# A change to a kernel

A Trainium2 kernel in raw Bass. Each change is traced through the code before it is run; then its result is given, and at the end why.

## The inputs

From the reference program:

~~~python
D_MODEL = 1024
BATCH = 1
SEQ = 256
DEPTH = 1
DEC_BATCH = 8
DEC_SEQ = 1
PAST_LEN = 2048
PAGE_SIZE = 128
POOL_WIDTH = D_MODEL // 2
POOL_GROUPS = 4
POOL_GROUP_DIM = POOL_WIDTH // POOL_GROUPS
POOL_WINDOWS = (2, 4, 8, 16)
POOL_HIST = max(POOL_WINDOWS) - 1
MLSTM_WIDTH = D_MODEL - POOL_WIDTH
MLSTM_HEADS = 4
HEAD_DIM = MLSTM_WIDTH // MLSTM_HEADS
CHUNK = 128
MIX_WIDTH = POOL_WIDTH + MLSTM_WIDTH
IN_COLS = POOL_WIDTH + 4 * MLSTM_WIDTH + 2 * MLSTM_HEADS
N_EXPERTS = 32
TOP_K = 4
D_FF = D_MODEL
SWIGLU_ALPHA = 1.702
SWIGLU_LIMIT = 7.0
MOE_BLOCK = 128
PLE_DIM = 256
DN_ALPHA = (2 * DEPTH) ** 0.25
DN_BETA = (8 * DEPTH) ** -0.25
LN_EPS = 1e-5
F32 = jnp.float32
kernel_name = 'hybrid_pool_mlstm_moe_deepnorm_step'
_drawn_inputs = setup_inputs
def setup_inputs(seed: int = 0) -> dict:
    key = jax.random.key(seed)
    ks = jax.random.split(key, 27)
    def nrm(k, shape, s):
        return s * jax.random.normal(k, shape, F32)
    H, dh = MLSTM_HEADS, HEAD_DIM
    return {
        'x_prompt': nrm(ks[0], (BATCH, SEQ, D_MODEL), 1.0),
        'x_sample': nrm(ks[1], (DEC_BATCH, DEC_SEQ, D_MODEL), 1.0),
        'state_pool': nrm(ks[2], (DEPTH, DEC_BATCH, POOL_HIST, POOL_WIDTH), 1.0),
        'state_mlstm_C': nrm(ks[3], (DEPTH, DEC_BATCH, H, dh, dh), 0.1),
        'state_mlstm_n': nrm(ks[4], (DEPTH, DEC_BATCH, H, dh), 0.1),
        'state_mlstm_m': nrm(ks[5], (DEPTH, DEC_BATCH, H), 0.5),
        'p_prompt': nrm(ks[6], (DEPTH, BATCH, SEQ, PLE_DIM), 1.0),
        'p_sample': nrm(ks[7], (DEPTH, DEC_BATCH, DEC_SEQ, PLE_DIM), 1.0),
        'w_in': nrm(ks[8], (DEPTH, D_MODEL, IN_COLS), D_MODEL ** -0.5),
        'b_i': nrm(ks[9], (DEPTH, H), 0.1),
        'b_f': jax.random.uniform(ks[10], (DEPTH, H), F32, 3.0, 6.0),
        'w_pool': nrm(ks[11], (DEPTH, POOL_GROUPS, POOL_GROUP_DIM, POOL_GROUP_DIM), POOL_GROUP_DIM ** -0.5),
        'pool_scale': 1.0 + nrm(ks[12], (DEPTH, POOL_WIDTH), 0.1),
        'mh_g': 1.0 + nrm(ks[13], (DEPTH, MLSTM_WIDTH), 0.1),
        'w_out': nrm(ks[14], (DEPTH, MIX_WIDTH, D_MODEL), DN_BETA * MIX_WIDTH ** -0.5),
        'ln1_g': 1.0 + nrm(ks[15], (DEPTH, D_MODEL), 0.1),
        'ln1_b': nrm(ks[16], (DEPTH, D_MODEL), 0.02),
        'w_router': nrm(ks[17], (DEPTH, D_MODEL, N_EXPERTS), D_MODEL ** -0.5),
        'b_router': nrm(ks[18], (DEPTH, N_EXPERTS), 0.01),
        'w_mlp1': nrm(ks[19], (DEPTH, N_EXPERTS, D_MODEL, 2 * D_FF), D_MODEL ** -0.5),
        'b_mlp1': nrm(ks[20], (DEPTH, N_EXPERTS, 2 * D_FF), 0.02),
        'w_mlp2': nrm(ks[21], (DEPTH, N_EXPERTS, D_FF, D_MODEL), DN_BETA * D_FF ** -0.5),
        'b_mlp2': nrm(ks[22], (DEPTH, N_EXPERTS, D_MODEL), 0.02),
        'ln2_g': 1.0 + nrm(ks[23], (DEPTH, D_MODEL), 0.1),
        'ln2_b': nrm(ks[24], (DEPTH, D_MODEL), 0.02),
        'w_ple': nrm(ks[25], (DEPTH, PLE_DIM, D_MODEL), DN_BETA * PLE_DIM ** -0.5),
        'w_ple_gate': nrm(ks[26], (DEPTH, D_MODEL, D_MODEL), D_MODEL ** -0.5),
    }
def setup_inputs(seed=0):
    import zlib
    import numpy as np
    out = dict(_drawn_inputs(seed))
    spreads = {}
    factors = {'b_router': 3.347, 'b_mlp1': 8.0, 'b_mlp2': 6.29, 'ln2_b': 2.974}
    for name, (base, spread) in spreads.items():
        noise = np.random.default_rng([zlib.crc32(name.encode()), seed]).standard_normal(out[name].shape)
        drawn = base * np.exp(spread * noise) if base else spread * noise
        out[name] = __import__('jax').numpy.asarray(drawn.astype(out[name].dtype))
    for name, factor in factors.items():
        out[name] = (out[name] * factor).astype(out[name].dtype)
    return out
~~~

## The kernel

This version passes the check below. Parts that the changes do not touch are left out, as marked.

~~~python
from contextlib import ExitStack
import numpy as np
import concourse.bass as bass
from concourse import mybir
F32 = mybir.dt.float32
BF16 = mybir.dt.bfloat16
I32 = mybir.dt.int32
U32 = mybir.dt.uint32
ALU = mybir.AluOpType
ACT = mybir.ActivationFunctionType
AX = mybir.AxisListType
P = 128
D = 1024
KD = D // P
SEQ = 256
SAMPLES = 8
TOK = SEQ + SAMPLES
# ... lines 18 to 23 left out
EXPERTS = 32
# ... lines 25 to 27 left out
BLOCK = 64
PASSES = -(-TOK // BLOCK)
STEP = 4
TABLE = PASSES * EXPERTS + 2 * STEP
GTABLE = TABLE + 1
FAR = 16384.0
ALPHA = 2.0 ** 0.25
# ... lines 35 to 37 left out
SLOTS = 16
SLOT = 2048
# ... lines 40 to 45 left out
C_ID, C_CAUSAL, C_BEFORE, C_ONES, C_SLOT = 0, 128, 256, 384, 512
# ... lines 47 to 51 left out
C_EPS = C_BLK + PASSES
# ... lines 53 to 79 left out
def build(nc, consts, x_prompt, x_sample, state_pool, state_C, state_n, state_m, p_prompt, p_sample,
# ... lines 81 to 84 left out
    with ExitStack() as ctx:
# ... lines 86 to 88 left out
        def sem(name):
            if name not in sems:
                sems[name] = ctx.enter_context(nc.semaphore(name))
            return sems[name]
        ctx.enter_context(nc.allow_non_contiguous_dma(reason="gate columns and small states"))
        ring = sb("ring", [P, SLOTS, SLOT])
        cst = sb("cst", [P, C_END])
        xreg = sb("xreg", [P, 3 * D])
        lnreg = sb("lnreg", [P, 2 * D])
        proj = sb("proj", [P, TILES, TOK])
# ... lines 99 to 109 left out
        stat = sb("stat", [P, 64])
# ... lines 111 to 113 left out
        ident = cst[:, C_ID:C_ID + P]
        ones = cst[:, C_ONES:C_ONES + P]
        eps = cst[:, C_EPS:C_EPS + 1]
        xtok = xreg[:, :].rearrange("p (c d) -> p c d", c=3)
# ... lines 118 to 121 left out
        vweighted = lnreg[:, 1024:1536].rearrange("p (h d) -> p h d", h=HEADS)
        CT = lnreg[:, 1536:2048].rearrange("p (h d) -> p h d", h=HEADS)
        softp = lnreg[0:HEADS, 0:256]
        logf = lnreg[0:HEADS, 256:512]
        cumf = lnreg[0:HEADS, 512:768]
        runmax = lnreg[0:HEADS, 768:1024]
        rows = lnreg[0:HEADS, 1024:1024 + 7 * P].rearrange("h (q t) -> h q t", q=7)
# ... lines 129 to 154 left out
        s_gate = stat[0:STATES, 0:2]
        s_col = [stat[0:STATES, 2 + i:3 + i] for i in range(14)]
        (S_M0, S_LF, S_INTER, S_M, S_NM, S_DW, S_SC, S_EMT, S_QK, S_NQ, S_DEN, S_R, S_T, S_RSTD) = range(14)
        s_bn = stat[0:STATES, 16:22]
        s_mv = stat[0:STATES, 22:24]
        h_bn = sb("h_bn", [P, HEADS, 6])
        h_mv = stat[:, 30:38].rearrange("p (h m) -> p h m", h=HEADS)
        h_rstd = stat[:, 38:42]
        ln_bn = stat[:, 42:54]
        row_bn = [ln_bn, h_bn[:, 0:2, :].rearrange("p h s -> p (h s)"), h_bn[:, 2:4, :].rearrange("p h s -> p (h s)")]
        row_mv = [stat[:, 30 + 2 * c:32 + 2 * c] for c in range(3)]
        row_rstd = [stat[:, 38 + c:39 + c] for c in range(3)]
        ln2_cols = small[:, 126:142].rearrange("p (s k) -> p s k", s=2)
        ln1_cols = small[:, 142:158].rearrange("p (s k) -> p s k", s=2)
        ln1_shift = [stat[:, 58 + c:59 + c] for c in range(3)]
# ... lines 170 to 180 left out
        def slots(s, n, width):
            return ring[:, s:s + n, :].rearrange("p s f -> p (s f)")[:, 0:width]
# ... lines 183 to 185 left out
        bsrc = ring[0:3 * EXPERTS, 14:16, :].rearrange("p s f -> p (s f)")[:, 0:3 * FF]
        moe = proj[:, :, :].rearrange("p t n -> p (t n)")
        off = [0]
        def part(n):
            off[0] += n
            return moe[:, off[0] - n:off[0]]
# ... lines 192 to 203 left out
        gate_table = part(3 * GTABLE).rearrange("p (c n) -> p c n", c=3)
        assert off[0] <= T_O * TOK
        onehot = part(3 * BLOCK).rearrange("p (c s) -> p c s", c=3)
        places = part(3 * 2 * EXPERTS).rearrange("p (c r e) -> p c r e", c=3, r=2)
        xgT = part(512).rearrange("p (q h s) -> p q h s", q=4, h=2)
        glu_at = off[0]
# ... lines 210 to 212 left out
        act_out = part(512)
        assert off[0] <= TILES * TOK
        sample_row = moe[0:SAMPLES, glu_at:glu_at + D]
        early_wple = moe[:, glu_at + 512:glu_at + 512 + 2 * D].rearrange("p (k n) -> p k n", k=2)
        assert glu_at + 512 + 2 * D <= TILES * TOK
        early_p = hist_mix[:, 512:1024].rearrange("p (i k) -> p i k", i=2)
        early_pT = moe[:, glu_at - 512:glu_at - 512 + 2 * (P + SAMPLES)].rearrange("p (k n) -> p k n", k=2)
        mix_flat = mixT[:, :, :].rearrange("p k n -> p (k n)")
        eout = mix_flat[:, 0:512]
        hotT = mix_flat[:, 512:512 + 2 * TOK].rearrange("p (b t) -> p b t", b=2)
        combine_in = mix_flat[:, 0:512 + 2 * TOK]
        embedded_rows = mix_flat[:, 1088:1088 + D]
        embedded_samples = hist_mix[:, 768:1024]
# ... lines 226 to 235 left out
        total = xT[:, :, :].rearrange("p k n -> p (k n)")[:, 0:2 * D].rearrange("p (c d) -> p c d", c=2)
        x2T = ring[:, 13:15, :].rearrange("p s f -> p (s f)")[:, 0:KD * TOK].rearrange("p (k n) -> p k n", k=KD)
# ... lines 238 to 250 left out
        def pair_place(slot):
            return ring[:, slot:slot + 2, :].rearrange("p s f -> p (s f)")
        def gate_out(c):
            return ring[:, 10 + c, 0:D]
        def final(c, n):
            return total[0:n, c, :] if c < 2 else xtok[0:n, 2, :]
        LAST_BANKS = {0: (bank[7], bank[4]), 1: (bank[2], bank[3]), 2: (bank[5], bank[0])}
        P_BANK = bank[1][:, 0:2 * P]
# ... lines 259 to 267 left out
        before = [2 if s < 4 else 1 if s < 10 else 0 for s in range(SLOTS)]
        @block.sync
        def _(sp):
            for c, (t0, n) in enumerate(CHUNKS):
                src = x_prompt[0, t0:t0 + n, :] if c < 2 else x_sample[:, 0, :]
                sp.dma_start(xtok[0:n, c, :], src).then_inc(sem(f"x_in{c}"), 16)
            def load_block(b):
                col = COLUMNS_IN[b]
                for half in range(2):
                    s = 2 * b + half
                    sp.dma_start(ring[:, s, :].rearrange("p (k n) -> p k n", k=4),
# ... lines 279 to 303 left out
            for i, src in enumerate((ln1_g, ln1_b)):
# ... lines 305 to 307 left out
            def load_w_out(s):
                sp.wait_ge(sem("tile_ps"), 4 * (s // 2) + 4)
                sp.dma_start(ring[:, s, :].rearrange("p (k n) -> p k n", k=2),
# ... lines 311 to 317 left out
            sp.dma_start(qb, q_row.partition_broadcast(P)).then_inc(sem("cq_in"), 16)
# ... lines 319 to 324 left out
            sp.dma_start(kb, k_row.partition_broadcast(P)).then_inc(sem("kb_in"), 16)
# ... lines 326 to 336 left out
            for c in range(2):
                sp.dma_start(xtok[:, c, :], x_prompt[0, c * P:(c + 1) * P, :]).then_inc(sem("x_again"), 16)
            sp.dma_start(xtok[0:SAMPLES, 2, :], x_sample[:, 0, :]).then_inc(sem("x_again"), 16)
# ... lines 340 to 342 left out
            sp.dma_start(early_p[:, 0, :], p_prompt[0, 0, P:2 * P, :]).then_inc(sem("p_in"), 16)
            sp.dma_start(early_p[0:SAMPLES, 1, :], p_sample[0, :, 0, :]).then_inc(sem("p_in"), 16)
            sp.wait_ge(sem("Cnew_done"), 1)
            load_next(10)
# ... lines 347 to 355 stand in the diff
            load_next(6)
            sp.wait_ge(sem("mix_ps"), 5)
            for n in range(12, SLOTS, 2):
# ... lines 359 to 370 left out
            npass = sp.value_load(extra[0:1, 0:1], min_val=0, max_val=PASSES - 1) + 1
            with sp.If(npass > 1):
                with sp.Fori(1, npass) as b:
# ... lines 374 to 376 left out
            used = npass * (EXPERTS * UNITS)
# ... lines 378 to 380 left out
            sp.dma_start(ring[:, 5, 0:PLE], p_prompt[0, 0, 0:P, :]).then_inc(sem("p_in"), 16)
            sp.dma_start(ring[:, 4, :].rearrange("p (k n) -> p k n", k=2),
                         w_ple[0].rearrange("(k p) n -> p k n", p=P)).then_inc(sem("ple_in"), 16)
            wait_slot(7)
            for i in range(4):
                if 6 + i == 8:
                    wait_slot(9)
                sp.dma_start(ring[:, 6 + i, :].rearrange("p (k n) -> p k n", k=2),
                             w_ple_gate[0, 256 * i:256 * i + 256, :].rearrange("(k p) n -> p k n", p=P))\
                  .then_inc(sem(f"pgate_in{i}"), 16)
            for i, src in enumerate((ln2_g, ln2_b)):
                sp.dma_start(lnreg[:, D * i:D * i + D], src.partition_broadcast(P).rearrange("p o d -> p (o d)"))\
# ... lines 393 to 405 left out
        def _(pe):
            pe.wait_ge(sem("ident_in"), 16)
            for g in range(6):
# ... lines 409 to 412 left out
                for k in range(4):
                    last = pe.transpose(bank[g][:, k * P:k * P + n],
                                        xtok[0:n, c, (4 * half + k) * P:(4 * half + k + 1) * P], ident[0:n, 0:n])
                last.then_inc(sem("xT_ps"), 1)
            pe.wait_ge(sem("xT_done"), 6)
            def project(t):
# ... lines 419 to 422 left out
                for k in range(KD):
# ... lines 424 to 426 left out
                    w = ring[:, s, :].rearrange("p (k n) -> p k n", k=4)
# ... lines 428 to 430 left out
            def turn_tokens(dst, first_tile, c):
                for h in range(HEADS):
                    last = pe.transpose(dst[:, h * P:(h + 1) * P], proj[:, first_tile + h, c * P:(c + 1) * P], ident)
# ... lines 434 to 442 left out
            def values(c, dst, dden):
                for h in range(HEADS):
                    pe.matmul(dst[:, h * P:(h + 1) * P], decayed[:, c, h, :], vtok[:, c, h, :], start=True, stop=True)
# ... lines 446 to 448 left out
            def memory(c, dst, dn):
# ... lines 450 to 492 left out
            def sample_rows(i):
# ... lines 494 to 498 left out
                pe.transpose(bank[6][0:STATES, i * HD:(i + 1) * HD], scol[:, i, :], ident).then_inc(sem("srow_ps"), 1)
# ... lines 500 to 563 left out
            last.then_inc(sem("cfin_ps"), 1)
# ... lines 565 to 608 left out
            pe.transpose(bank[7][0:STATES, 0:P], scq, ident).then_inc(sem("scq_ps"), 1)
# ... lines 610 to 613 left out
            for h in range(HEADS):
                pe.transpose(bank[4][:, h * P:(h + 1) * P], CT[:, h, :], ident)
            pe.transpose(bank[3][0:HEADS, 0:P], nstate, ident).then_inc(sem("cfin_ps"), 1)
            pe.wait_ge(sem("sample_heads"), 2)
            pe.transpose(bank[7][:, P:P + STATES], srow[:, SY, :], ident[0:STATES, 0:STATES])\
              .then_inc(sem("scq_ps"), 1)
            pe.wait_ge(sem("hT_done"), 2)
            pe.wait_ge(sem("p_in"), 32)
            for i, n in ((0, P), (1, SAMPLES)):
                for k in range(2):
                    last = pe.transpose(bank[6][:, 256 * k + P * i:256 * k + P * i + n],
                                        early_p[0:n, i, k * P:(k + 1) * P], ident[0:n, 0:n])
            last.then_inc(sem("pT_ps"), 1)
            pe.wait_ge(sem("shT_done"), 1)
            pe.wait_ge(sem("cfin_done"), 3)
            for k in range(KD):
                w = ring[:, k // 2, :].rearrange("p (k n) -> p k n", k=2)
# ... lines 631 to 648 left out
            def early_embedding(half, ks):
                for k in ks:
                    last = pe.matmul(EMBED_BANKS[1][half][:, :], early_pT[:, k, 0:P],
                                     early_wple[:, k, 512 * half:512 * half + 512], start=(k == 0), stop=(k == 1))
                if ks[-1] == 1:
                    last.then_inc(sem("ple_ps"), 1)
            pe.wait_ge(sem("ple_in"), 16)
            for k in range(2):
                for q in range(4):
                    last = pe.matmul(EMBED_BANKS[2][0][32 * q:32 * q + SAMPLES, 0:256], early_pT[:, k, P:P + SAMPLES],
                                     early_wple[:, k, 256 * q:256 * q + 256], start=(k == 0), stop=(k == 1))
            last.then_inc(sem("ple_ps"), 1)
# ... lines 661 to 673 left out
            count_places(0, (2, 1))
            count_places(2, (1,))
            logit_rows(2)
# ... lines 677 to 683 stand in the diff
                        last = pe.matmul(bank[2][BLOCK * h:BLOCK * (h + 1), :], onehot[0:m, c, 0:BLOCK],
                                         xtok[0:m, c, 512 * h:512 * h + 512], start=(c == 0), stop=(c == 2))
                last.then_inc(sem("gathered"), 1)
            def turn_places():
                pe.wait_ge(sem("passes_ready"), 1)
                for c, (t0, n) in enumerate(CHUNKS):
                    last = pe.transpose(bank[3][0:2 * EXPERTS, t0:t0 + n],
                                        places[0:n, c].rearrange("p r e -> p (r e)"), ident[0:n, 0:n])
# ... lines 692 to 695 left out
            def combine(c, buffer, banks=(bank[7], bank[4])):
                if c < 2:
                    for h in range(2):
                        half = slice(BLOCK * h, BLOCK * (h + 1))
                        last = pe.matmul(banks[h][:, :], hotT[half, buffer, c * P:(c + 1) * P], eout[half, :],
                                         start=True, stop=True)
                else:
                    for q in range(4):
                        for h in range(2):
                            half = slice(BLOCK * h, BLOCK * (h + 1))
                            last = pe.matmul(banks[h][32 * q:32 * q + SAMPLES, 0:P], hotT[half, buffer, SEQ:TOK],
                                             eout[half, q * P:(q + 1) * P], start=True, stop=True)
                last.then_inc(sem("comb_ps"), 1)
            def turn_gathered():
                for q in range(4):
                    last = pe.transpose(bank[6][:, q * P:(q + 1) * P], xg_of_pairs[:, q // 2, q % 2, :], ident)
                last.then_inc(sem("xgT_ps"), 1)
            def expert(n, j):
                i4 = n - j
                pe.wait_ge(sem("xgT_done"), n + 1)
                pe.wait_ge(sem("h_read"), n * 2 + 1)
                for t in range(2):
                    for q in range(2):
                        col = FF * t + 512 * q
                        pe.matmul(bank[q][BLOCK * t:BLOCK * (t + 1), :], sel[:, j % 2, 0:BLOCK],
                                  bias_parts[:, col:col + 512], start=True, stop=False)
                for k in range(KD):
                    u = UNITS * j + k
# ... lines 724 to 730 stand in the diff
                            col = FF * t + 512 * q
                            last = pe.matmul(bank[q][BLOCK * t:BLOCK * (t + 1), :], xgT[:, k % 4, k // 4, :],
                                             ring[:, s, col:col + 512], start=False, stop=(k == KD - 1))
# ... lines 734 to 747 stand in the diff
                pe.wait_ge(sem("hotT_done"), n + 1)
                spread_places((j + 1) % 2)
                for m in range(4):
                    if m == 0:
                        pe.wait_ge(sem("act_ready"), n * 2 + 2)
                    last = pe.transpose(bank[3][:, m * P:(m + 1) * P], act_out[:, m * P:(m + 1) * P], ident)
# ... lines 754 to 757 left out
                for h in range(2):
                    pe.matmul(bank[4][BLOCK * h:BLOCK * (h + 1), :], sel[:, j % 2, 0:BLOCK],
                              bias_parts[:, 2 * FF + 512 * h:2 * FF + 512 * h + 512], start=True, stop=False)
                pe.wait_ge(sem("aT_done"), n + 1)
                for k in range(8):
# ... lines 763 to 766 left out
                    w = ring[:, s, :].rearrange("p (a f) -> p a f", a=2)
                    t, m = k // 4, k % 4
                    for h in range(2):
                        last = pe.matmul(bank[4][BLOCK * h:BLOCK * (h + 1), :], aT[:, m, BLOCK * t:BLOCK * (t + 1)],
                                         w[:, k % 2, 512 * h:512 * h + 512], start=False, stop=(k == 7))
# ... lines 772 to 790 stand in the diff
            pe.wait_ge(sem("hotT_done"), npass * EXPERTS + 1)
            combine(0, (STEP - 1) % 2, LAST_BANKS[0])
# ... lines 793 to 804 stand in the diff
                return ring[:, 6 + k // 2, :].rearrange("p (k n) -> p k n", k=2)[:, k % 2, :]
            def embedding():
                for half in range(2):
# ... lines 808 to 810 left out
                    last.then_inc(sem("ple_ps"), 1)
            def turn_x2(c, before):
                n = CHUNKS[c][1]
                for half in range(2):
# ... lines 815 to 817 left out
                    for k in range(4):
                        kk = 4 * half + k
                        last = pe.transpose((bank[7], bank[4])[half][:, k * P:k * P + n],
                                            final(c, n)[:, kk * P:(kk + 1) * P], ident[0:n, 0:n])
# ... lines 822 to 842 left out
            pe.wait_ge(sem("ple_done"), 5)
# ... lines 844 to 854 left out
        def _(dve):
            counts = {}
            def step(ins, name="dve_chain"):
                counts[name] = counts.get(name, 0) + 1
                ins.then_inc(sem(name), 1)
                dve.wait_ge(sem(name), counts[name])
            TT = dve.tensor_tensor
            TS = dve.tensor_scalar
            STT = dve.scalar_tensor_tensor
# ... lines 864 to 878 left out
            def more(ins, name="dve_chain"):
                counts[name] = counts.get(name, 0) + 1
                ins.then_inc(sem(name), 1)
            empty_tile(0)
            dve.wait_ge(sem("cst_in"), 16)
            more(dve.tensor_copy(before16, cst[:, C_BEFORE:C_BEFORE + P]))
            more(dve.tensor_copy(ones16, ones))
            more(dve.memset(far_row, FAR))
            more(dve.memset(mask, 0.0))
# ... lines 888 to 895 left out
            step(STT(softp, fgate[:, :], -1.0, fgate[:, :], ALU.mult, ALU.min), "soft_ready")
# ... lines 897 to 992 left out
            dve.engine_nop().then_inc(sem("vtok_done"), 1)
# ... lines 994 to 1036 left out
            step(TT(hout[:, 1], hout[:, 1], bank[5][:, :].rearrange("p (h t) -> p h t", h=HEADS), ALU.add))
            step(TT(den, bank[3][:, 12:16], sc1, ALU.mult))
            step(TT(den, den, bank[3][:, 8:12], ALU.add), "num_done")
# ... lines 1040 to 1042 left out
            step(TT(CT, CT, bank[4][:, :].rearrange("p (h d) -> p h d", h=HEADS), ALU.add))
            step(TT(nstate, nstate, dec_b, ALU.mult))
            step(TT(nstate, nstate, bank[3][:, 16:20], ALU.add), "ct_ready")
            dve.wait_ge(sem("scq_ps"), 1)
            step(TS(srow[:, SCQ, :], bank[7][0:STATES, 0:P], s_col[S_SC], None, ALU.mult))
            step(STT(srow[:, SY, :], srow[:, SV, :], s_col[S_QK], srow[:, SCQ, :], ALU.mult, ALU.add))
            step(STT(s_col[S_T], s_col[S_DEN], -1.0, s_col[S_DEN], ALU.mult, ALU.max))
# ... lines 1050 to 1059 left out
            for h in range(HEADS):
                ins = STT(mixT[:, 4 + h, SEQ:TOK],
# ... lines 1062 to 1064 left out
            def half_stats(c, half, x):
                n = CHUNKS[c][1]
                more(dve.bn_stats(row_bn[c][0:n, 6 * half:6 * half + 6], x))
            def moments(c, name):
                n = CHUNKS[c][1]
                dve.wait_ge(sem("dve_chain"), counts["dve_chain"])
                more(dve.bn_aggr(row_mv[c][0:n, :], row_bn[c][0:n, :]), name)
            def ln1_scale(i, c):
# ... lines 1073 to 1077 left out
                more(STT(row_term[0:n, c, :], row_terms[0:n, 0:EXPERTS], ln1_shift[c][0:n, :],
                         row_terms[0:n, EXPERTS:2 * EXPERTS], ALU.mult, ALU.add))
            def residual(c, half, b):
                x = xtok[:, c, 512 * half:512 * half + 512]
                step(STT(x, x, ALPHA, b[:, :], ALU.mult, ALU.add), "rows_summed")
                half_stats(c, half, x)
            def route(i):
# ... lines 1085 to 1088 left out
                step(STT(logits[0:n, c, :], logits_bank[c][0:n, P:P + EXPERTS], row_rstd[c][0:n, :], row_term[0:n, c, :],
                         ALU.mult, ALU.add))
# ... lines 1091 to 1095 left out
                with nc.allow_low_precision(reason="a sum of zeros and at most one one"):
                    step(dve.tensor_reduce(mask[0:n, c, :], oh4[0:n].rearrange("p k e -> p e k"), AX.X, ALU.add),
                         "mask_ready")
            def peak_of(i):
                c = ORDER[i]
                n = CHUNKS[c][1]
                more(TS(peak[0:n, c:c + 1], top[0:n, c, 0:1], -1.0, None, ALU.mult), "top_ready")
            def gates_of(i):
# ... lines 1104 to 1106 left out
                step(dve.tensor_tensor_reduce(weight[0:n, c, :], weight[0:n, c, :], mask[0:n, c, :], 1.0, 0.0, ALU.mult,
                                              ALU.add, gate_sum[0:n, c, 0:1]))
# ... lines 1109 to 1118 left out
            x = xtok[0:SAMPLES, 2, :]
            step(STT(x, x, ALPHA, mix2, ALU.mult, ALU.add), "rows_summed")
# ... lines 1121 to 1127 left out
            route(1)
            peak_of(0)
            peak_of(1)
# ... lines 1131 to 1137 stand in the diff
            first = pos_table[:, :, 0:EXPERTS]
            step(STT(first, mask, -FAR, bank[3][:, 0:3 * EXPERTS].rearrange("p (c e) -> p c e", c=3), ALU.mult, ALU.add))
            def one_hot(n, parity):
                TT(onehot, cst[:, C_SLOT:C_SLOT + BLOCK].unsqueeze(1).to_broadcast([P, 3, BLOCK]),
                   pos_table[:, :, bass.ds(n, 1)].to_broadcast([P, 3, BLOCK]), ALU.is_equal).then_inc(sem("onehot_ready"), 1)
                dve.tensor_copy(sel[:, parity, :], cst[0:3 * EXPERTS, bass.ds(n + C_SEL, 1)]
                                .to_broadcast([3 * EXPERTS, P])).then_inc(sem("onehot_ready"), 1)
            def hot_turned(n, parity):
                dve.wait_ge(sem("hotT_ps"), n + 1)
                TS(hotT[:, parity, :], bank[5][:, 0:TOK], cst[:, bass.ds(n + C_PLACE, 1)], None, ALU.is_equal)\
                  .then_inc(sem("hotT_done"), 1)
            def ln1_over(i):
                return ln1_rows_of_pairs[:, i, :].rearrange("p (h q) -> p q h", h=2).unsqueeze(3).to_broadcast([P, 4, 2, BLOCK])
            def turned(n):
                dve.wait_ge(sem("xgT_ps"), n + 1)
                TT(xgT, bank[6][:, :].rearrange("p (q h s) -> p q h s", q=4, h=2), ln1_over(0), ALU.mult)\
                  .then_inc(sem("xgT_scaled"), 1)
                dve.wait_ge(sem("xgT_scaled"), n + 1)
                TT(xgT, xgT, ln1_over(1), ALU.add).then_inc(sem("xgT_done"), 1)
            def accumulate(c, n, ins_bank):
                if c < 2:
                    for h in range(2):
                        s = slice(512 * h, 512 * h + 512)
                        ins = STT(total[:, c, s], ins_bank[h][:, :], gate_table[:, c, bass.ds(n, 1)], total[:, c, s],
                                  ALU.mult, ALU.add)
                else:
                    for h in range(2):
                        s = slice(P * h, P * h + P)
                        ins = STT(sample_sum[:, s], ins_bank[h][:, 0:P], gate_table[:, 2, bass.ds(n, 1)], sample_sum[:, s],
                                  ALU.mult, ALU.add)
                ins.then_inc(sem("comb_read"), 1)
            def expert(n, j):
# ... lines 1170 to 1177 left out
                for q in range(2):
# ... lines 1179 to 1186 left out
                    STT(lin[:, q, :], lin[:, q, :], 1.0, glu[:, q, :], ALU.add, ALU.mult).then_inc(sem("h_read"), 1)
                    dve.wait_ge(sem("h_read"), n * 2 + q + 2)
# ... lines 1189 to 1195 left out
            dve.engine_nop().then_inc(sem("h_read"), 1)
            dve.engine_nop().then_inc(sem("comb_read"), 1)
            one_hot(0, 0)
            more(dve.tensor_copy(places, first.unsqueeze(2).to_broadcast([P, 3, 2, EXPERTS])))
# ... lines 1200 to 1202 left out
            step(dve.tensor_reduce(gsum[:, 1:2], idx4, AX.X, ALU.add))
            dve.wait_ge(sem("dve_chain"), counts["dve_chain"])
            step(dve.tensor_copy(extra[:, :], gsum[:, 1:2]), "passes_ready")
            more(dve.memset(sample_sum, 0.0))
            for c in range(3):
                more(TT(pos_table[:, c, EXPERTS:PASSES * EXPERTS].rearrange("p (b e) -> p b e", b=PASSES - 1),
                        first[:, c, :].unsqueeze(1).to_broadcast([P, PASSES - 1, EXPERTS]),
# ... lines 1210 to 1229 stand in the diff
            dve.wait_ge(sem("sample_moved"), 7)
            with dve.Fori(0, npass * EXPERTS, STEP) as n:
                for j in range(STEP):
                    expert(n + j, j)
            done = npass * (3 * EXPERTS)
            def last_sum(c):
                for half in range(2):
                    s = slice(512 * half, 512 * half + 512)
                    step(STT(total[:, c, s], LAST_BANKS[c][half][:, :], gate_table[:, c, bass.ds(npass * EXPERTS, 1)],
                             total[:, c, s], ALU.mult, ALU.add))
                    half_stats(c, half, total[:, c, s])
                dve.engine_nop().then_inc(sem("comb_read"), 1)
            def normalise(i, c):
                n = CHUNKS[c][1]
                dve.wait_ge(sem("row_rstd"), i + 4)
                step(dve.reciprocal(row_rstd[c][0:n, :], row_rstd[c][0:n, :]))
                for s in (slice(0, 512), slice(512, 1024)):
                    x = final(c, n)[:, s]
                    z = x if c < 2 else sample_row[:, s]
                    more(TS(x, z, row_mv[c][0:n, 0:1], row_rstd[c][0:n, :], ALU.subtract, ALU.mult), "ln2_ready")
            def affine(i, c):
# ... lines 1251 to 1256 left out
                step(TT(x, x, lnreg[0:n, 0:D], ALU.mult))
                step(TT(x, x, lnreg[0:n, D:2 * D], ALU.add))
            def output(c, s, sig, embedded, rows=None):
# ... lines 1260 to 1262 left out
                dve.wait_ge(sem("ple_done"), embedded)
                step(TT(gate, gate, (ring[0:n, c, :] if rows is None else rows)[:, s], ALU.mult))
                step(TT(final(c, n)[:, s], final(c, n)[:, s], gate, ALU.add), "y_done")
# ... lines 1266 to 1274 stand in the diff
            normalise(1, 1)
            dve.wait_ge(sem("sample_moved"), 11)
            for half in range(2):
                half_stats(2, half, sample_row[:, 512 * half:512 * half + 512])
            moments(2, "row_mv")
            normalise(2, 2)
# ... lines 1281 to 1285 left out
            output(2, slice(0, D), 6, 9)
# ... lines 1287 to 1289 left out
        def _(act):
            act.dma_start(ident, consts[:, C_ID:C_ID + P]).then_inc(sem("ident_in"), 16)
# ... lines 1292 to 1298 left out
            def empty_tile(t):
# ... lines 1300 to 1302 left out
                elif T_K <= t < T_V:
# ... lines 1304 to 1343 left out
            for src, dst in ((s_gate[:, 0:1], S_DW), (s_col[S_INTER], S_SC)):
                act.activation(s_col[dst], src, ACT.Exp, bias=s_col[S_NM]).then_inc(sem("s_exp_done"), 1)
# ... lines 1346 to 1357 left out
            def root(out_, in_, name):
                act.activation(out_, in_, ACT.Sqrt, bias=eps[0:in_.shape[0], :]).then_inc(sem(name), 1)
# ... lines 1360 to 1375 left out
            act.wait_ge(sem("cfin_ps"), 1)
# ... lines 1377 to 1382 left out
            act.wait_ge(sem("cfin_ps"), 2)
# ... lines 1384 to 1389 left out
            def ln1_rows(i, c, turned):
# ... lines 1391 to 1393 left out
                for half in range(2):
                    x = xtok[0:n, c, 512 * half:512 * half + 512]
# ... lines 1396 to 1415 left out
            act.wait_ge(sem("pT_ps"), 1)
            act.wait_ge(sem("shT_done"), 1)
            act.copy(early_pT, bank[6][:, :].rearrange("p (k n) -> p k n", k=2)[:, :, 0:P + SAMPLES]).then_inc(sem("pT_done"), 1)
# ... lines 1419 to 1432 left out
            turned_rows(1, 1, 5)
            ln1_root(2, 1)
            parts_out(2)
# ... lines 1436 to 1444 stand in the diff
                for q in range(2):
                    act.wait_ge(sem("halves_ready"), n * 4 + 2 * q + 1)
                    act.activation(sig[:, q, :], glu[:, q, :], ACT.Sigmoid, scale=SIG).then_inc(sem("sig_ready"), 1)
                act.wait_ge(sem("gathered"), n + 2)
                act.copy(hist_mix[:, 0:512], bank[2][:, :]).then_inc(sem("xg_copied"), 1)
                act.wait_ge(sem("aT_ps"), n + 1)
                act.copy(aT, bank[3][:, :].rearrange("p (m s) -> p m s", m=4)).then_inc(sem("aT_done"), 1)
                act.wait_ge(sem("units_used"), n * UNITS + UNITS)
# ... lines 1453 to 1458 stand in the diff
                act.copy(gate_table[32 * q:32 * q + SAMPLES, 2, :], gate_table[0:SAMPLES, 2, :])\
                   .then_inc(sem("sample_moved"), 1)
            act.wait_ge(sem("sample_begun"), 1)
            for q in range(4):
                act.copy(sample_sum[32 * q:32 * q + SAMPLES, :].rearrange("b (h j) -> b h j", h=2),
                         sample_row.rearrange("b (h q j) -> b q h j", h=2, q=4)[:, q])\
                   .then_inc(sem("sample_moved"), 1)
            act.wait_ge(sem("passes_ready"), 1)
            npass = act.value_load(extra[0:1, 0:1], min_val=0, max_val=PASSES - 1) + 1
# ... lines 1468 to 1478 stand in the diff
                root(row_rstd[c][0:n, :], row_mv[c][0:n, 1:2], "row_rstd")
            def turned_x2(i, c, ks):
                t0, n = CHUNKS[c]
# ... lines 1482 to 1487 left out
            def embedded():
                for half in range(2):
                    act.wait_ge(sem("ple_ps"), 4 + half)
                    act.copy(ring[:, 0, 512 * half:512 * half + 512], EMBED_BANKS[0][half][:, :]).then_inc(sem("ple_done"), 1)
# ... lines 1492 to 1500 left out
            act.wait_ge(sem("comb_read"), npass * (3 * EXPERTS) + 3)
            for q in range(4):
                act.copy(sample_row.rearrange("b (h q j) -> b q h j", h=2, q=4)[:, q],
# ... lines 1504 to 1510 left out
            for q in range(4):
                act.copy(ring[0:SAMPLES, 2, 256 * q:256 * q + 256], embedded_samples[32 * q:32 * q + SAMPLES, :])\
                   .then_inc(sem("ple_done"), 1)
# ... lines 1514 to 1520 left out
        def _(pool):
            chain = [0]
            def step(ins):
                chain[0] += 1
                ins.then_inc(sem("pool_chain"), 1)
                pool.wait_ge(sem("pool_chain"), chain[0])
            step(pool.memset(window[:, :, 0:16], 0.0))
            pool.wait_ge(sem("cst_in"), 16)
            for g, w in enumerate(WINDOWS):
# ... lines 1530 to 1534 left out
                while shift < w:
                    step(pool.tensor_tensor(window[:, 1 - src, 16:], window[:, src, 16:],
                                            window[:, src, 16 - shift:16 + SEQ - shift], ALU.add))
# ... lines 1538 to 1543 left out
                step(pool.tensor_tensor(hs, hs, u[:, SEQ:TOK], ALU.add))
# ... lines 1545 to 1550 left out
                pool.engine_nop().then_inc(sem("z_ready"), 1)
# ... lines 1552 to 1559 left out
            pool.engine_nop().then_inc(sem("scq_parts"), 1)
# ... lines 1561 to 1566 left out
            pool.engine_nop().then_inc(sem("wr_ready"), 1)
# ... lines 1568 to 1572 left out
            by_states(Cst, Cst, kb, ALU.add)
            pool.engine_nop().then_inc(sem("Cnew_done"), 1)
# ... lines 1575 to 1579 left out
            pool.dma_start(m_prompt[0].rearrange("b h -> h b"), m2).then_inc(sem("small_out"), 16)
            pool.wait_ge(sem("sn_ready"), 1)
            pool.dma_start(n_sample[0].rearrange("b h k -> (b h) k"), srow[:, SN, :]).then_inc(sem("small_out"), 16)
            pool.dma_start(m_sample.rearrange("o b h -> (b h) o"), s_col[S_M]).then_inc(sem("small_out"), 16)
# ... lines 1584 to 1589 stand in the diff
                pool.wait_ge(sem("gate4_ready"), i + 1)
                step(pool.tensor_scalar(table, weight[0:n, c, :].unsqueeze(1).to_broadcast([n, PASSES, EXPERTS]),
                                        gate_sum[0:n, c, 1:2], None, ALU.mult))
            pool.engine_nop().then_inc(sem("gates_table"), 1)
            pool.wait_ge(sem("total_ready"), 2)
            for i, src in enumerate((ln2_g, ln2_b)):
                pool.dma_start(ln2_cols[:, i, :], src[0].rearrange("(k p) -> p k", p=P)).then_inc(sem("ln2_cols_in"), 16)
INPUTS = ["x_prompt", "x_sample", "state_pool", "state_mlstm_C", "state_mlstm_n", "state_mlstm_m", "p_prompt",
          "p_sample", "w_in", "b_i", "b_f", "w_pool", "pool_scale", "mh_g", "w_out", "ln1_g", "ln1_b", "w_router",
          "b_router", "w_mlp1", "b_mlp1", "w_mlp2", "b_mlp2", "ln2_g", "ln2_b", "w_ple", "w_ple_gate"]
OUTPUTS = [(1, SEQ, D), (SAMPLES, 1, D), (1, 1, HIST, 4 * P), (1, 1, HEADS, HD, HD), (1, 1, HEADS, HD), (1, 1, HEADS),
# ... lines 1601 to 1614 left out
~~~

## The check

Each version is built for the chip and then run in the instruction-level simulator with its race detector on. The run must end, and the outputs must be finite and agree with the reference within bounds. A version can fail by a data race, a semaphore race, a deadlock, NaN or inf, wrong values, a read of memory that it has not written, or a refusal by the build. The simulator fills memory that was never written with NaN and refuses most reads of bytes that still belong to an earlier tile.

## Change 1, to the kernel above

~~~diff
--- before.py
+++ after.py
@@ -347,9 +347,6 @@
             sp.wait_ge(sem("hT_ps"), 2)
             sp.dma_start(lnreg[:, 0:D], ln1_g.partition_broadcast(P).rearrange("p o d -> p (o d)"))\
               .then_inc(sem("ln1_in"), 16)
-            sp.wait_ge(sem("cfin_ps"), 2)
-            sp.dma_start(lnreg[:, D:2 * D], ln1_b.partition_broadcast(P).rearrange("p o d -> p (o d)"))\
-              .then_inc(sem("ln1_in"), 16)
             sp.wait_ge(sem("shT_done"), 1)
             sp.dma_start(early_wple, w_ple[0].rearrange("(k p) n -> p k n", p=P)).then_inc(sem("ple_in"), 16)
             sp.wait_ge(sem("C_out"), 16)
@@ -677,7 +674,7 @@
             early_embedding(0, (0, 1))
             pe.wait_ge(sem("mask_ready"), 3)
             count_places(1, ()).then_inc(sem("pos_ps"), 1)
-            early_embedding(1, (0, 1))
+            early_embedding(1, (0,))
             def gather(n):
                 for c, (_, m) in enumerate(CHUNKS):
                     for h in range(2):
@@ -724,7 +721,7 @@
                     s = slot_of(u)
                     if k % 2 == 0:
                         pe.wait_ge(sem(f"slot{s}"), i4 * 12 + 16 * (before[s] + landings(u)))
-                    if k == 4:
+                    if k == 5:
                         pe.wait_ge(sem("comb_read"), n * 3 + 3)
                     for q in range(2):
                         for t in range(2):
@@ -734,14 +731,14 @@
                         if k == KD - 1 and q == 0:
                             last.then_inc(sem("first_half"), 1)
                     last.then_inc(sem("units_used"), 1)
-                    if k == 0:
+                    if k == 1:
                         pe.wait_ge(sem("out_done"), n + 1)
                         pe.wait_ge(sem("comb_read"), n * 3 + 1)
                         combine(0, (j + 1) % 2)
-                    elif k == 2:
+                    elif k == 3:
                         pe.wait_ge(sem("comb_read"), n * 3 + 2)
                         combine(1, (j + 1) % 2)
-                    elif k == 4:
+                    elif k == 5:
                         combine(2, (j + 1) % 2)
                 pe.wait_ge(sem("onehot_ready"), n * 2 + 4)
                 gather(n + 1)
@@ -772,19 +769,28 @@
                     if k % 2 == 1:
                         last.then_inc(sem("units_used"), 1)
             pe.wait_ge(sem("ln1_ready"), 6)
-            pe.wait_ge(sem("onehot_ready"), 2)
+            pe.wait_ge(sem("onehot_ready"), 1)
             gather(0)
             turn_places()
             pe.wait_ge(sem("xg_copied"), 1)
             turn_gathered()
             pe.wait_ge(sem("places_split"), 1)
             pe.wait_ge(sem("ple_done"), 1)
+            pe.wait_ge(sem("onehot_ready"), 2)
             spread_places(0)
+            early_embedding(1, (1,))
+            pe.wait_ge(sem("ln1_in"), 48)
             pe.wait_ge(sem("passes_ready"), 1)
             npass = pe.value_load(extra[0:1, 0:1], min_val=0, max_val=PASSES - 1) + 1
             with pe.Fori(0, npass * EXPERTS, STEP) as n:
                 for j in range(STEP):
                     expert(n + j, j)
+            pe.wait_ge(sem("p_in"), 48)
+            pe.wait_ge(sem("h_read"), npass * (2 * EXPERTS) + 1)
+            pe.wait_ge(sem("xgT_done"), npass * EXPERTS + 1)
+            for k in range(2):
+                last = pe.transpose(P_BANK[:, k * P:(k + 1) * P], ring[:, 5, k * P:(k + 1) * P], ident)
+            last.then_inc(sem("pT_ps"), 1)
             pe.wait_ge(sem("out_done"), npass * EXPERTS + 1)
             done = npass * (3 * EXPERTS)
             pe.wait_ge(sem("comb_read"), done + 1)
@@ -793,12 +799,6 @@
             combine(2, (STEP - 1) % 2, LAST_BANKS[2])
             pe.wait_ge(sem("xg_copied"), npass * EXPERTS + 1)
             combine(1, (STEP - 1) % 2, LAST_BANKS[1])
-            pe.wait_ge(sem("p_in"), 48)
-            pe.wait_ge(sem("h_read"), npass * (2 * EXPERTS) + 1)
-            pe.wait_ge(sem("xgT_done"), npass * EXPERTS + 1)
-            for k in range(2):
-                last = pe.transpose(P_BANK[:, k * P:(k + 1) * P], ring[:, 5, k * P:(k + 1) * P], ident)
-            last.then_inc(sem("pT_ps"), 1)
             pT = ring[:, 5, 768:768 + 2 * P].rearrange("p (k n) -> p k n", k=2)
             wple_sb = ring[:, 4, :].rearrange("p (k n) -> p k n", k=2)
             def gate_weights(k):
@@ -1131,7 +1131,10 @@
             dve.wait_ge(sem("mix_ps"), 5)
             residual(1, 1, bank[5])
             moments(1, "row_mv")
-            more(dve.memset(combine_in, 0.0))
+            step(dve.memset(combine_in, 0.0))
+            for half in range(2):
+                more(dve.memset(hotT[BLOCK * half:BLOCK * half + 1, 1, :], 1.0))
+            dve.engine_nop().then_inc(sem("sum_cleared"), 1)
             ln1_scale(2, 1)
             route(2)
             dve.wait_ge(sem("pos_ps"), 1)
@@ -1210,20 +1213,19 @@
                         cst[:, C_BLK + 1:C_BLK + PASSES].unsqueeze(2).to_broadcast([P, PASSES - 1, EXPERTS]), ALU.add))
             def begin_sum(dst, c, name):
                 n = CHUNKS[c][1]
-                step(STT(dst, xtok[0:n, c, :], ALPHA, lnreg[0:n, 0:D], ALU.mult, ALU.mult))
-                step(STT(dst, lnreg[0:n, D:2 * D], ALPHA, dst, ALU.mult, ALU.add), name)
-            dve.wait_ge(sem("ln1_in"), 32)
-            dve.wait_ge(sem("ple_ps"), 3)
-            begin_sum(sample_row, 2, "sample_begun")
+                step(STT(dst, xtok[0:n, c, :], ALPHA, lnreg[0:n, 0:D], ALU.mult, ALU.mult), name)
+            dve.wait_ge(sem("ln1_in"), 16)
+            begin_sum(total[:, 0, :], 0, "total_ready")
             dve.wait_ge(sem("pos_ps"), 2)
             step(dve.tensor_copy(place_parts, bank[3][0:2 * EXPERTS, 0:TOK]))
             lower = slice(EXPERTS, 2 * EXPERTS)
             step(TT(place_parts[lower, :], bank[3][lower, 0:TOK], place_parts[lower, :], ALU.subtract), "places_split")
             turned(0)
             hot_turned(0, 0)
+            dve.wait_ge(sem("ple_ps"), 3)
+            begin_sum(sample_row, 2, "sample_begun")
             for i in range(3):
                 gates_of(i)
-            begin_sum(total[:, 0, :], 0, "total_ready")
             begin_sum(total[:, 1, :], 1, "total_ready")
             dve.wait_ge(sem("passes_ready"), 1)
             npass = dve.value_load(extra[0:1, 0:1], min_val=0, max_val=PASSES - 1) + 1
@@ -1266,9 +1268,9 @@
             dve.wait_ge(sem("comb_ps"), done + 1)
             last_sum(0)
             moments(0, "row_mv")
+            normalise(0, 0)
             dve.wait_ge(sem("comb_ps"), done + 2)
             accumulate(2, npass * EXPERTS, LAST_BANKS[2])
-            normalise(0, 0)
             dve.wait_ge(sem("comb_ps"), done + 3)
             last_sum(1)
             moments(1, "row_mv")
@@ -1436,9 +1438,14 @@
             ln1_rows(2, 1, 5)
             act.wait_ge(sem("ple_ps"), 1)
             act.copy(embedded_samples, EMBED_BANKS[2][0][:, 0:256]).then_inc(sem("ple_done"), 1)
+            act.wait_ge(sem("sum_cleared"), 1)
             for half in range(2):
+                act.dma_start(eout[BLOCK * half:BLOCK * half + 1, :], ln1_b[0:1, 512 * half:512 * half + 512])\
+                   .then_inc(sem("ln1_in"), 16)
+            def embedded_early(half):
                 act.wait_ge(sem("ple_ps"), half + 2)
                 act.copy(embedded_rows[:, 512 * half:512 * half + 512], EMBED_BANKS[1][half][:, :]).then_inc(sem("ple_done"), 1)
+            embedded_early(0)
             for i in range(3):
                 top_exp(i)
             def expert(n, j):
@@ -1453,6 +1460,7 @@
                 act.copy(eout, bank[4][:, :]).then_inc(sem("out_done"), 1)
             act.wait_ge(sem("gathered"), 1)
             act.copy(hist_mix[:, 0:512], bank[2][:, :]).then_inc(sem("xg_copied"), 1)
+            embedded_early(1)
             act.nop().then_inc(sem("out_done"), 1)
             act.wait_ge(sem("gates_table"), 1)
             for q in range(1, 4):
@@ -1468,11 +1476,11 @@
             with act.Fori(0, npass * EXPERTS, STEP) as n:
                 for j in range(STEP):
                     expert(n + j, j)
-            warm = stat[:, 57:58]
-            act.activation(warm, eps, ACT.Sqrt)
             pT = ring[:, 5, 768:768 + 2 * P].rearrange("p (k n) -> p k n", k=2)
             act.wait_ge(sem("pT_ps"), 2)
             act.copy(pT, P_BANK.rearrange("p (k t) -> p k t", k=2)).then_inc(sem("pT_done"), 1)
+            warm = stat[:, 57:58]
+            act.activation(warm, eps, ACT.Sqrt)
             def last_root(i, c):
                 n = CHUNKS[c][1]
                 act.wait_ge(sem("row_mv"), i + 4)
@@ -1584,6 +1592,7 @@
             pool.dma_start(pool_sample[0, :, 0:HIST - 1, :], state_pool[0, :, 1:HIST, :]).then_inc(sem("small_out"), 16)
             pool.dma_start(pool_prompt[0, 0], urow[0:HIST, :]).then_inc(sem("small_out"), 16)
             step(pool.memset(gate_table, 0.0))
+            step(pool.memset(gate_table[:, :, 0:1], ALPHA))
             for i, c in enumerate(ORDER):
                 n = CHUNKS[c][1]
                 table = gate_table[0:n, c, 1:1 + PASSES * EXPERTS].rearrange("p (b e) -> p b e", b=PASSES)
~~~

### Trace

1. The hunks, in order.
- SP: drops the `ln1_b` load into `lnreg[:, D:2*D]` with its `cfin_ps` >= 2 wait. One `ln1_g` load stays on `ln1_in`.
- PE: `early_embedding(1, (0,))` runs before the gathers, `(1,)` after `spread_places(0)`.
- PE expert: combines move from k = 0, 2, 4 to k = 1, 3, 5, and the `comb_read` n*3+3 wait moves with them.
- PE prologue and tail: the `onehot_ready` wait is split into 1 and 2; a new wait `ln1_in` >= 48; the P_BANK transposes (bank 1) move before the last combines.
- DVE: `combine_in` is cleared by `step`, hotT rows 0 and 64 of buffer 1 become 1.0, new semaphore `sum_cleared`.
- DVE: `begin_sum` loses its bias term; `ln1_in` wait 32 becomes 16; `total[:, 0]` begins first, the sample row later.
- DVE tail: `normalise(0, 0)` precedes `accumulate(2)`.
- ACT: two DMAs put the `ln1_b` halves in `eout` rows 0 and 64, each adding 16 to `ln1_in`; the embedded copies are split; the warm-up Sqrt follows the pT copy.
- Pool: `gate_table[:, :, 0:1]` becomes ALPHA.

2. Does the bias arrive numerically? At n = 0, j = 0 the combine uses buffer (0+1)%2 = 1. For h = 0 hotT row 0 is one and the rest zero, and `eout` row 0 holds `ln1_b[0:512]`; for h = 1 the row is 64 and the columns 512:1024. `banks[h]` is therefore ln1_b half h for each token. `accumulate` multiplies by `gate_table[:, c, 0]` = ALPHA, so total gains ALPHA*ln1_b, the removed term. For samples, bank rows 32q hold `ln1_b[512h+128q+j]`, which matches the `b (h q j)` split of `sample_row`. The sum is right.

3. Are the seeds overwritten early? `hot_turned(0, 0)` writes buffer 0. Buffer 1 is next written after `spread_places(1)` in expert 0, behind all three combines on PE, and the Trainium skill (TensorE page) says matmuls complete in program order. ACT rewrites `eout` after `units_used` n*UNITS+UNITS. Both seeds survive until used.

4. Does the DMA into `eout` race with the memset? The memset is a `step`, waited for completion before `sum_cleared` is incremented, and ACT waits `sum_cleared` >= 1. The hotT memsets touch columns 512 on, not `eout` columns 0:512. Starts at partitions 0 and 64 fit. PE's `ln1_in` >= 48 needs all three loads: 16+16+16, which is exact.

5. What may meet the DVE's `dve.wait_ge(sem("ln1_in"), 16)`? The next instruction, `begin_sum(total[:, 0, :], 0, ...)`, reads `lnreg[0:n, 0:D]`, so the wait is meant for SP's `ln1_g` load. Before, there were two loads and the wait was 32, so both were complete. Now three DMAs from two queues add to it:
   - SP: `ln1_g`, issued after `hT_ps` >= 2.
   - ACT: two `ln1_b` halves, issued after `ple_ps` >= 1 and `sum_cleared` >= 1.

   Does ACT issue only after the `ln1_g` data has landed? `sum_cleared` comes from DVE after `mix_ps` 5, with no printed `ln1_in` wait ahead of it. `ple_ps` 1 comes from PE after `ple_in` >= 16, the `early_wple` load that SP issues after `ln1_g`. The DMA page of the Trainium skill states that completion is not FIFO per issuing engine, and that two in-flight DMAs sharing one semaphore can satisfy a wait through partial counts of each.

   Could ACT's DMAs be ordered after the DVE wait instead? ACT issues them before `embedded_early(0)` and `top_exp`. DVE increments `sum_cleared` well before `ln1_scale(2, 1)`, `route(2)` and the `ln1_in` wait. Nothing printed holds ACT behind that wait. Whether the wait can be met by different increments stays the doubt.

6. Is there another ordering of `ln1_g` before DVE? The old 32 wait stood directly before the first printed lnreg reader, and no other printed line waits on `ln1_in` before it. Some lines are left out. In time `ln1_g` probably lands long before, so the value may be right in a run.

7. Does the split embedding deadlock? PE: gather(0), turn_places, `xg_copied` 1, turn_gathered, `places_split`, `ple_done` 1, `onehot_ready` 2, spread_places, then k = 1 gives `ple_ps` 3. DVE raises `places_split` before its own `ple_ps` 3 wait; `turned(0)` and `hot_turned(0, 0)` need only earlier PE work. ACT copies `hist_mix` and raises `xg_copied` before `embedded_early(1)`. The `out_done` nop follows that copy, and PE waits for it only at k = 1 of expert 0. No cycle. `EMBED_BANKS` is left out; the printed intermediate writes are in banks 2, 3 and 6, and the placement of spread_places is unseen.

8. Does the sample row keep its guard? `early_wple` overlaps it from `glu_at + 512`, and `ple_ps` >= 3 still stands before `begin_sum(sample_row, ...)`. Moving total 0 earlier touches `xT` and `xtok` chunk 0; its ACT ordering lies in lines left out, so nothing is claimed.

9. Expert shift and tail. At n = 0 the combines wait `comb_read` 1, 2, 3, with one initial increment and one per accumulate; combine 2's wait at k = 5 precedes the unit's matmuls, and DVE can accumulate chunks 0 and 1 by then. In the tail, P_BANK is bank 1, still guarded by `h_read` and `xgT_done`, and ACT's pT copy needs only those transposes. `normalise(0, 0)` needs `row_rstd` 4, which follows `row_mv` 4 from the preceding `moments(0)`. No stall.

10. Weighing: arithmetic, seeds and progress hold. The likely fault is `ln1_in` >= 16, shared by increments from the SP and ACT queues. The same gap, if real, leaves the `lnreg` read unordered with its load. The forecast is a semaphore race at that wait, with a data race on `lnreg` second.

Verdict before the run: it fails with a semaphore race (chance of passing: 8 in 100).

### Result

The version failed with a data race.

~~~text
RaceCondition: Single-core race (core 0)
WRITE(proj) without proper synchronization with prior op READ(proj) which is PE instruction #457, but this WRITE is only synchronized with PE instructions through #455.
Prior Instruction I-1211 :  PE Matmult out=[dt.float32@bank7_set:[[512, 128], [1, 512]]] in=[dt.float32@proj_set+4676:[[5280, 128], [1, 512]], dt.float32@proj_set+2252:[[5280, 128], [1, 128]]] start_tensor_calc=False stop_tensor_calc=True tile_size=(128, 128) tile_position=(0, 0)  update:S[ple_ps]++1
Current Instruction I-2324 : DVE TensorTensor wait:S[xgT_ps]>=1 out=[dt.float32@proj_set+2116:[[5280, 128], [1, 512]]] in=[dt.float32@bank6_set:[[512, 128], [1, 512]], dt.float32@ln1_rows_of_pairs_set:[[16, 128], [1, 4], [4, 2], [0, 64]]] op=AluOpType.mult  update:S[xgT_scaled]++1
~~~

## Trying a fix

The PE instruction is the `ple_ps` matmul of `early_embedding(1, (1,))`; DVE's write is the first `TT(xgT, ...)` of `turned(0)`. `early_pT` starts at `glu_at - 512`, exactly where `xgT` starts: 2116. The matmul's `proj_set+2252` is 2116 + 136, its k = 1 half. `turned(0)` waits only for `xgT_ps` >= 1, raised by `turn_gathered()`, and the change puts that matmul later. Its read must precede `turn_gathered()`; placing it after `turn_places()` keeps the split. The move also left bank 7, the matmul's output, weakly guarded: ACT's copy now follows `xg_copied`, and the sequencer's `act.nop()` is no completion signal, so PE needs `ple_done` >= 3. The `ln1_b` halves also get their own semaphore.

~~~diff
--- before.py
+++ after.py
@@ -773,4 +773,5 @@
             gather(0)
             turn_places()
+            early_embedding(1, (1,))
             pe.wait_ge(sem("xg_copied"), 1)
             turn_gathered()
@@ -779,6 +780,6 @@
             pe.wait_ge(sem("onehot_ready"), 2)
             spread_places(0)
-            early_embedding(1, (1,))
-            pe.wait_ge(sem("ln1_in"), 48)
+            pe.wait_ge(sem("ple_done"), 3)
+            pe.wait_ge(sem("ln1_bias_in"), 32)
             pe.wait_ge(sem("passes_ready"), 1)
             npass = pe.value_load(extra[0:1, 0:1], min_val=0, max_val=PASSES - 1) + 1
@@ -1442,5 +1443,5 @@
             for half in range(2):
                 act.dma_start(eout[BLOCK * half:BLOCK * half + 1, :], ln1_b[0:1, 512 * half:512 * half + 512])\
-                   .then_inc(sem("ln1_in"), 16)
+                   .then_inc(sem("ln1_bias_in"), 16)
             def embedded_early(half):
                 act.wait_ge(sem("ple_ps"), half + 2)
~~~

PE completes the `early_pT` read before `xgT_ps` can rise. ACT reaches `ple_done` 3 without waiting for the expert loop, so the new PE wait cannot close a cycle. `ln1_in` 16 now means `ln1_g`, and 32 on the new semaphore means both bias halves. The risks are one more semaphore, a left-out reader of `ln1_in`, and a second ordering fault in the moved sums or tail that the first report hid. The traced arithmetic holds, so passing is likelier than not. Chance of passing: 77 in 100.

The patched version passed the check.

The run confirms that the race is gone and the build and counts hold; the patched version was not run on a chip. The patch cures the fault and keeps the split, but gives up the k = 1 matmul's place behind `spread_places(0)`. The `ple_done` wait before the loop stands earlier than `combine(0, ...)` needs. A DVE wait on `ple_ps` >= 3 before `turned(0)` was another place. Neither that wait nor the separate `ln1_b` semaphore was tested alone.

## Why change 1 failed

An engine's write must be ordered behind an earlier reader of the same bytes on another engine; the rule comes from the message and the code. Formerly both k parts preceded `turn_gathered()` in PE order, so DVE's `xgT_ps` wait covered their reads. DVE also waited for `ple_ps` >= 3 before `turned(0)`, and the change moved that wait behind it.

A chip could be harmed. DVE raises `places_split` just before `turned(0)`, while PE must pass that wait before the moved matmul, so the matmul can multiply gathered rows instead of `p_prompt`.

The trace in hindsight. Step 7 went wrong. It placed `turned(0)` and the k = 1 matmul side by side, but tested only for deadlock: "need only earlier PE work". Step 8 checked the overlap of `early_wple` and never that of `early_pT`, though the printed definitions show the alias.

Step 7's "The `out_done` nop follows that copy" is true of the program order, but the step did not ask whether the copy has completed when PE passes that wait. The Trainium skill (PSUM page) says a nop's increment is no completion signal. In the failing version no printed PE wait before `combine(0, ...)` covers `ple_done` 3. This second hazard was not run as a failure.

The forecast fault of steps 5, 6 and 10, `ln1_in` >= 16, is not what the check reported, and the patched version removes the shared count. Printed lines do order the `ln1_g` load before the `ln1_b` halves: ACT issues them after `ple_ps` 1, which PE raises after `ple_in` >= 16, the full count of SP's later `early_wple` load on the same queue and the same 16 engines. Step 6 calls the old wait's place the first printed `lnreg` reader, which is false: DVE's `TT(CT, CT, ...)` reads `lnreg` earlier, though not the loaded `ln1_g`. An uncounted increment is safe if it comes after the wait or after the increments that the wait counted.

To carry over. When a matmul is moved past a semaphore increment on its engine, list every buffer it reads with its aliases in the shared region, and check that each later writer is ordered behind something raised by the matmul at its new place, or by later work that completes after it. When a copy is moved to just before a `nop` that signals, check that a wait on the copy's own semaphore, or on the completion of a later instruction of the same in-order engine, stands before its source is overwritten.
